# A change to a kernel

A Trainium2 kernel in raw Bass. Each change is traced through the code before it is run; then its result is given, and at the end why.

## The inputs

From the reference program:

~~~python
D_MODEL = 1024
BATCH = 1
SEQ = 1024
DEPTH = 1
CONV_CH = D_MODEL // 2
CONV_WIDTH = 31
DA_HEADS = 4
DA_HEAD_DIM = 64
DA_V_DIM = 2 * DA_HEAD_DIM
ATTN_W = DA_HEADS * DA_V_DIM
N_BRANCH = 2
COL_CONV = 2 * CONV_CH
COL_Q = DA_HEADS * 2 * DA_HEAD_DIM
COL_K = DA_HEADS * 2 * DA_HEAD_DIM
COL_V = ATTN_W
COL_GATE = N_BRANCH * D_MODEL
IN_COLS = COL_CONV + COL_Q + COL_K + COL_V + COL_GATE
N_GROUPS = 4
EXPERTS_PER_GROUP = 8
N_EXPERTS = N_GROUPS * EXPERTS_PER_GROUP
TOP_K_IN_GROUP = 2
D_EXPERT = D_MODEL // 2
Q_BLOCK = 128
ROW_BLOCK = 128
EPS = 1e-6
HEAD_DIM = 64
RWKV_HEADS = 4
RWKV_N = 64
RWKV_W = RWKV_HEADS * RWKV_N
RWKV_DECAY_RANK = 64
RWKV_AAA_RANK = 64
RWKV_GATE_RANK = 128
RWKV_LN_EPS = 64e-5
MLSTM_HEADS = 4
MLSTM_DV = 64
MLSTM_DK = 32
MLSTM_W = MLSTM_HEADS * MLSTM_DV
MLSTM_CONV = 4
MLSTM_CHUNK = 64
GATE_SOFTCAP = 15.0
SWA_Q_HEADS = 4
SWA_KV_HEADS = 2
SWA_WINDOW = 128
SWA_W = SWA_Q_HEADS * HEAD_DIM
SWA_KV_W = SWA_KV_HEADS * HEAD_DIM
FOX_HEADS = 4
def setup_inputs(seed=0):
    out = dict(first_inputs(seed))
    for name, value in second_inputs(seed + 1).items():
        if name != "x":
            out[name + "_2"] = value
    return out
def setup_inputs(seed=0):
    import zlib
    import numpy as np
    out = dict(_drawn_inputs(seed))
    spreads = {}
    factors = {'lambda_q1': 3.038,
     'b_router_group': 3.118,
     'b_router_expert': 3.335,
     'rwkv_w_up_2': 4.029,
     'rwkv_ln_b_2': 6.377,
     'mlstm_conv_b_2': 4.361,
     'mlstm_b_i_2': 8.0,
     'swa_sinks_2': 42.885,
     'ffn_conv_b_2': 5.223}
    for name, (base, spread) in spreads.items():
        noise = np.random.default_rng([zlib.crc32(name.encode()), seed]).standard_normal(out[name].shape)
        drawn = base * np.exp(spread * noise) if base else spread * noise
        out[name] = jnp.asarray(drawn.astype(out[name].dtype))
    for name, factor in factors.items():
        out[name] = (out[name] * factor).astype(out[name].dtype)
    return out
~~~

## The kernel

This version passes the check below. Parts that the changes do not touch are left out, as marked.

~~~python
import math
from contextlib import ExitStack
import numpy as np
import concourse.bass as bass
from concourse import mybir
F32 = mybir.dt.float32
F32R = mybir.dt.float32r
I32 = mybir.dt.int32
U32 = mybir.dt.uint32
ACT = mybir.ActivationFunctionType
ALU = mybir.AluOpType
AX = mybir.AxisListType.X
P = 128
S = 1024
D = 1024
NT = S // P
KT = D // P
HALF = 512
EPS = 1e-6
NEG = -1e30
CONV_CH, TAPS = 512, 31
CT = CONV_CH // P
HEADS, HD, VD = 4, 64, 128
LAM_INIT = 0.8 - 0.6 * math.exp(0.0)
GROUPS, EPG = 4, 8
EXPERTS = GROUPS * EPG
DE = 512
FT = DE // P
ROWS = 2 * S + EXPERTS * P
BLOCKS = ROWS // P
# ... lines 31 to 36 left out
FFT = DFF // P
# ... lines 38 to 68 left out
    for table, names in (("shape_consts", [n for n in parts if n not in for_mixers + for_rwkv]), ("mixer_consts", for_mixers),
                         ("rwkv_consts", for_rwkv)):
# ... lines 71 to 77 left out
CONST_PLACES = shape_constants()[1]
# ... lines 79 to 94 left out
class Kernel:
    def __init__(self, nc, A, out, ctx):
        self.nc, self.A, self.out, self.ctx = nc, A, out, ctx
        self.ps = ctx.enter_context(nc.psum_tensor("banks", [P, 8, HALF], F32))
# ... lines 99 to 104 left out
        self.row_squares = self.sb(self.ctx, "row_squares", [P, NT])
# ... lines 106 to 108 left out
        self.ident_r, self.causal_r, self.causal_t_r = (self.sb(self.ctx, f"{name}_r", [P, P], F32R) for name in ("ident", "causal", "causal_t"))
    def sem(self, name):
        self.sems.append(self.nc.alloc_semaphore(name))
        return self.sems[-1]
# ... lines 113 to 116 left out
    def sb(self, scope, name, shape, dt=F32, side=None):
        return scope.enter_context(self.nc.sbuf_tensor(name, shape, dt, side=side))
    def dram(self, name, shape, dt=F32):
        return self.nc.dram_tensor(name, shape, dt).ap()
    def const(self, name):
        table, a, b = CONST_PLACES[name]
        return self.tables[table][:, a:b]
    def vec(self, name, j=0, n=1):
        tile, row, _ = self.vplaces[name]
        return self.vectors[:, tile * P + row + j:tile * P + row + j + n]
# ... lines 127 to 129 left out
    nc, A = K.nc, K.A
    tiles = vector_places()[1]
    x_landed = [K.sem(f"x_landed{h}") for h in range(2)]
    zeroed, landed, const_landed = K.sem("rows_zeroed"), K.sem("rows_landed"), K.sem("const_landed")
    turned, lam_landed, lam_dot, lam_exp = K.sem("rows_turned"), K.sem("lam_landed"), K.sem("lam_dot"), K.sem("lam_exp")
    squared, meaned, rooted = K.sem("n1_squared"), K.sem("n1_meaned"), K.sem("n1_rooted")
    loads = 0
    with ExitStack() as scope, nc.Block() as block:
        rows = K.sb(scope, "vector_rows", [P, tiles, P])
# ... lines 139 to 141 left out
        exps = K.sb(scope, "lam_exps", [P, 2])
        junk = K.sb(scope, "n1_junk", [P, D])
        ss = K.row_squares
# ... lines 145 to 157 left out
        def _(sp):
            sp.dma_start(K.tables["shape_consts"][:], A["shape_consts"]).then_inc(const_landed, 16)
            for j, name in enumerate(("lambda_q1", "lambda_q2", "lambda_k1", "lambda_k2")):
                sp.dma_start(lam4[:, j, :], A[name].to_broadcast([P, HD])).then_inc(lam_landed, 16)
            sp.wait_ge(zeroed, 1)
            for dst, src in sources:
                sp.dma_start(dst, src).then_inc(landed, 16)
        @block.tensor
        def _(pe):
            pe.wait_ge(const_landed, 16)
            pe.wait_ge(landed, 16 * len(sources))
            for t in range(tiles):
                mm = nc.tensor.transpose(K.ps[:, 0, t * P:(t + 1) * P], rows[:, t, :], K.const("ident"))
            mm.then_inc(turned, 1)
# ... lines 172 to 208 left out
def norm_and_turn(K, tag, x, gain, hi, lo, room, landed=None, keep=None):
    nc = K.nc
    squared, meaned, rooted, rated, begun = (K.sem(f"{tag}_{n}") for n in ("squared", "meaned", "rooted", "rated", "begun"))
    scaled, turned, gained, rounded = (K.sem(f"{tag}_{n}") for n in ("scaled", "turned", "gained", "rounded"))
    with ExitStack() as scope, nc.Block() as block:
        junk = None if landed is None else K.sb(scope, f"{tag}_junk", [P, D])
        ss = K.row_squares
# ... lines 216 to 221 left out
            def _(sp):
                sp.dma_start(keep.rearrange("(t p) d -> p t d", p=P), x[:]).then_inc(x_kept, 16)
                sp.wait_ge(x_kept, 16)
# ... lines 225 to 236 left out
            def scale(t, b):
                act.wait_ge(turned, t + 1)
                act.sem_inc(begun, 1)
                nc.scalar.activation(xn[:, b, :], x[:, t, :], ACT.Copy, scale=rstd[:, bass.ds(t, 1)]).then_inc(scaled, 1)
# ... lines 241 to 289 left out
        self.K, self.x, self.rstd, self.gain, self.hi, self.lo, self.xn = K, x, rstd, gain, hi, lo, xn
        self.whole = whole.rearrange("p b (k n) -> p b k n", k=KT)
        self.scaled, self.turned, self.gained, self.rounded, self.parted = (K.sem(f"{tag}_{n}") for n in
            ("scaled", "turned", "gained", "rounded", "parted"))
    def scale(self, act, t):
        if t >= 2:
            act.wait_ge(self.turned, t - 1)
        self.K.nc.scalar.activation(self.xn[:, t % 2, :], self.x[:, t, :], ACT.Copy, scale=self.rstd[:, t:t + 1]).then_inc(self.scaled, 1)
# ... lines 298 to 338 left out
        mm = self.K.nc.tensor.matmul
# ... lines 340 to 357 left out
        self.y, self.junk, self.weights, self.dest, self.results, self.keep = y, junk, weights, dest, results, keep
        self.SLOTS = y.shape[1]
        self.gathered = [K.sem(f"{tag}_gathered{t}") for t in range(NT)]
        self.added, self.squared, self.meaned, self.rooted, self.rated = (K.sem(f"{tag}_{n}") for n in
            ("added", "squared", "meaned", "rooted", "rated"))
# ... lines 363 to 395 left out
    def add(self, dve, t):
        dve.wait_ge(self.gathered[t], 32)
        for c in range(2):
            last = self.K.nc.vector.scalar_tensor_tensor(self.x[:, t, :], self.y[:, t % self.SLOTS, c, :], self.weights[:, t, c:c + 1],
                                                         self.x[:, t, :], ALU.mult, ALU.add)
            if c == 0:
                dve.drain()
        last.then_inc(self.added, 1)
    def mean(self, dve, q):
        pair = self.rstd[:, 2 * q:2 * q + 2]
        dve.wait_ge(self.squared, q + 1)
        self.K.nc.vector.tensor_scalar(pair, pair, 1.0 / D, EPS, ALU.mult, ALU.add).then_inc(self.meaned, 1)
# ... lines 408 to 434 left out
def project_columns(K, tag, weight, h_hi, h_lo, units, slabs, norm, gates=None, stores=None, beside=None):
    nc = K.nc
    stores = stores or {}
    U, C = len(units), KT * len(slabs)
    w_in = weight.rearrange("o (k p) n -> p (o k) n", p=P)
    widths = [max(at + n for _, n, at in pieces) for pieces, _ in slabs]
    landed = [K.sem(f"{tag}_landed{b}") for b in range(2)]
    rounded, split, projected, chunked, kept, gates_kept = (K.sem(f"{tag}_{n}") for n in
        ("rounded", "split", "projected", "chunked", "kept", "gates_kept"))
    SLOTS = 4
    stored = [K.sem(f"{tag}_stored{b}") for b in range(SLOTS)] if stores else []
    with ExitStack() as scope, nc.Block() as block:
        w = K.sb(scope, f"{tag}_w", [P, 2, KT * P])
        w_hi = K.sb(scope, f"{tag}_w_hi", [P, 2, KT * P], F32R)
        w_lo = K.sb(scope, f"{tag}_w_lo", [P, 2, KT * P], F32R)
# ... lines 450 to 575 left out
        def _(pool):
            norm.on_gpsimd(pool)
            for n, m in enumerate(sizes):
                pool.wait_ge(rounded, n + 1)
                nc.gpsimd.tensor_tensor(w_lo[:, n % 2, 0:m], w[:, n % 2, 0:m], w_hi[:, n % 2, 0:m].bitcast(F32), ALU.subtract) \
                    .then_inc(split, 1)
# ... lines 582 to 594 left out
def project_first(K, h_hi, h_lo, x, conv, qkv, gates, norm):
    nc = K.nc
    PAD = TAPS - 1
    A_UNITS, SLABS, B_UNITS, SLOTS = 2 * CT, 3, 2 * KT, 4
    GROUPS_QK, WIDTH = 4 * HEADS, 2 * HALF
# ... lines 600 to 607 left out
    landed = [K.sem(f"p_landed{b}") for b in range(2)]
    stored = [K.sem(f"p_stored{b}") for b in range(SLOTS)]
    rounded, split, projected, chunked, kept, gated, convolved = (K.sem(f"p_{n}") for n in
        ("rounded", "split", "projected", "chunked", "kept", "gated", "convolved"))
# ... lines 612 to 627 left out
        w_hi = K.sb(scope, "p_w_hi", [P, 2, KT * P], F32R)
        w_lo = K.sb(scope, "p_w_lo", [P, 2, KT * P], F32R)
        stage = K.sb(scope, "p_stage", [P, SLOTS, HALF])
        c_rstd = K.sb(scope, "cn_rstd", [P, S])
        ss = K.sb(scope, "qk_ss", [P, NT, GROUPS_QK])
# ... lines 633 to 781 left out
        def _(pool):
            for n in range(CHUNKS_BEFORE + B_UNITS):
                pool.wait_ge(rounded, n + 1)
                nc.gpsimd.tensor_tensor(w_lo[:, n % 2, 0:size(n)], w[:, n % 2, 0:size(n)], w_hi[:, n % 2, 0:size(n)].bitcast(F32),
                                        ALU.subtract).then_inc(split, 1)
# ... lines 787 to 802 left out
            def scale(t):
                place = qkv[:, t, 0:WIDTH].rearrange("p (g n) -> p g n", g=GROUPS_QK)
                tt(place, place, rstd[:, t, :].unsqueeze(2).to_broadcast([P, GROUPS_QK, HD]), ALU.mult).then_inc(q_scaled, 1)
# ... lines 806 to 849 left out
def group_norm_and_turn(K, tag, src, groups, gain, dst, gate=None):
# ... lines 851 to 853 left out
    squared, summed, meaned, rooted, scaled, turned, kept = (K.sem(f"{tag}_{n}") for n in
        ("squared", "summed", "meaned", "rooted", "scaled", "turned", "kept"))
    with ExitStack() as scope, nc.Block() as block:
        sq = K.sb(scope, f"{tag}_sq", [P, 2, width])
        ss = K.sb(scope, f"{tag}_ss", [P, NT, groups])
# ... lines 859 to 861 left out
        def _(act):
            with act.Fori(0, NT // 2) as i:
                for b in range(2):
                    act.wait_ge(summed, i * 2 + (b + 1))
                    nc.scalar.activation(sq[:, b, :], src[:, i * 2 + b, :], ACT.Square).then_inc(squared, 1)
            act.wait_ge(meaned, 1)
            nc.scalar.activation(rstd[:], ss[:], ACT.Sqrt).then_inc(rooted, 1)
# ... lines 869 to 882 left out
            def scale(t, b):
                dve.wait_ge(turned, t + 1)
                nc.vector.tensor_tensor(
                    xn[:, b, :].rearrange("p (g n) -> p g n", g=groups),
                    src[:, bass.ds(t, 1), :].rearrange("p o (g n) -> p (o g) n", g=groups),
                    rstd[:, bass.ds(t, 1), :].rearrange("p o g -> p (o g)").unsqueeze(2).to_broadcast([P, groups, size]),
                    ALU.mult).then_inc(scaled, 1)
# ... lines 890 to 917 left out
def part_rows(K, tag, jobs, slots=None):
    nc = K.nc
    rounded, split = K.sem(f"{tag}_rounded"), K.sem(f"{tag}_split")
    with ExitStack() as scope, nc.Block() as block:
        hi, lo = slots or (K.sb(scope, f"{tag}_{part}", [P, 2, S], F32R) for part in ("hi", "lo"))
        count = hi.shape[1]
        stored = [K.sem(f"{tag}_stored{b}") for b in range(count)]
        @block.scalar
        def _(act):
            for n, (src, _, _) in enumerate(jobs):
                if n >= count:
                    act.wait_ge(stored[n % count], 32 * (n // count))
                nc.scalar.activation(hi[0:src.shape[0], n % count, :], src, ACT.Copy).then_inc(rounded, 1)
        @block.vector
        def _(dve):
            for n, (src, _, _) in enumerate(jobs):
                m = src.shape[0]
                dve.wait_ge(rounded, n + 1)
                nc.vector.tensor_tensor(lo[0:m, n % count, :], src, hi[0:m, n % count, :].bitcast(F32), ALU.subtract).then_inc(split, 1)
        @block.sync
        def _(sp):
            for n, (src, to_hi, to_lo) in enumerate(jobs):
                sp.wait_ge(split, n + 1)
                sp.dma_start(to_hi, hi[0:src.shape[0], n % count, :].bitcast(F32)).then_inc(stored[n % count], 16)
                sp.dma_start(to_lo, lo[0:src.shape[0], n % count, :].bitcast(F32)).then_inc(stored[n % count], 16)
            for b in range(count):
                sp.wait_ge(stored[b], 32 * len(range(b, len(jobs), count)))
CHUNKS = [(half, j, max(half * HALF, j * P), (half + 1) * HALF - max(half * HALF, j * P))
          for half in range(2) for j in range(4 * (half + 1))]
def soft_attention(K, tag, q_tiles, k_tiles, values, v_col, dv, o, paired, exps_room, turned_room, decay=None):
    nc = K.nc
    pairs = q_tiles.shape[1]
# ... lines 950 to 958 left out
    kept = [K.sem(f"{tag}_kept{x}") for x in range(outs)]
    k_made, q_made, k_split, q_split, filled, scored, peaked, exped, combined, turned, weighed, finished = (K.sem(f"{tag}_{n}") for n in
        ("k_made", "q_made", "k_split", "q_split", "filled", "scored", "peaked", "exped", "combined", "turned", "weighed", "finished"))
    shared = K.sem(f"{tag}_shared")
    decay_landed = [K.sem(f"{tag}_decay_landed{i}") for i in range(pairs)] if decay is not None else None
    with ExitStack() as scope, nc.Block() as block:
# ... lines 965 to 990 left out
            def _(pool):
                pool.wait_ge(filled, 1)
                for i in range(pairs):
                    for x in range(2):
                        if i >= 2:
                            pool.wait_ge(scored, last_score(i - 2, x))
                        pool.dma_start(k2[(1 - x) * HD:(1 - x) * HD + 2, slot(i, x), :], decay[2 * i + x]).then_inc(decay_landed[i], 16)
# ... lines 998 to 1063 left out
        def _(act):
# ... lines 1065 to 1073 left out
            def exps(u, x):
# ... lines 1075 to 1078 left out
                nc.scalar.activation(exps_of(u, x), score_bank(x, (t + 1) * P).rearrange("p (j n) -> p j n", n=P), ACT.Exp, bias=low[:, x, t:t + 1],
                                     accum_out=mass[:, x, t:t + 1]).then_inc(exped, 1)
# ... lines 1081 to 1180 left out
def merge_branches(K, gates, conv, o, room, merged):
    nc, A = K.nc, K.A
# ... lines 1183 to 1187 left out
    landed = [K.sem(f"m_landed{b}") for b in range(2)]
    gate_landed = [K.sem(f"m_gate_landed{b}") for b in range(RING)]
    (rounded, split, projected, gated, conv_rounded, conv_split, squared, summed, meaned, rooted, scaled, turned, gained, o_rounded,
     o_split) = (K.sem(f"m_{n}") for n in ("rounded", "split", "projected", "gated", "conv_rounded", "conv_split", "squared", "summed",
                                           "meaned", "rooted", "scaled", "turned", "gained", "o_rounded", "o_split"))
    with ExitStack() as scope, nc.Block() as block:
        w_hi = K.sb(scope, "m_w_hi", [P, 2, CT * P], F32R)
        w_lo = K.sb(scope, "m_w_lo", [P, 2, CT * P], F32R)
# ... lines 1196 to 1199 left out
        ss = K.sb(scope, "m_ss", [P, NT, HEADS])
# ... lines 1201 to 1236 left out
                    last = nc.tensor.transpose(K.ps[:, 4 + t % 2, j * P:(j + 1) * P], o[:, t, j * P:(j + 1) * P], K.const("ident"))
# ... lines 1238 to 1264 left out
        def _(pool):
            for n in range(2 * C):
                pool.wait_ge(rounded, n + 1)
                nc.gpsimd.tensor_tensor(w_lo[:, n % 2, :], w[:, n % 2, :], w_hi[:, n % 2, :].bitcast(F32), ALU.subtract).then_inc(split, 1)
        @block.vector
        def _(dve):
            tt = nc.vector.tensor_tensor
            def times_gate(n, h):
# ... lines 1273 to 1277 left out
                if branch == 0:
                    tt(merged[:, c, tokens], bank, g[:, n % RING, tokens], ALU.mult).then_inc(gated, 1)
                else:
                    tt(g[:, n % RING, tokens], bank, g[:, n % RING, tokens], ALU.mult)
                    dve.drain()
                    tt(merged[:, c, tokens], merged[:, c, tokens], g[:, n % RING, tokens], ALU.add).then_inc(gated, 1)
            def scale(t):
                place = o[:, t, :].rearrange("p (g n) -> p g n", g=HEADS)
                tt(place, place, rstd[:, t, :].unsqueeze(2).to_broadcast([P, HEADS, P]), ALU.mult).then_inc(scaled, 1)
            def times_gain(t):
# ... lines 1288 to 1290 left out
                tt(whole[:, t % 2].rearrange("p (k n) -> p k n", n=P), K.ps[:, 4 + t % 2, :].rearrange("p (k n) -> p k n", n=P),
                   K.head_gain[:].unsqueeze(2).to_broadcast([P, HEADS, P]), ALU.mult).then_inc(gained, 1)
            def rest(t):
                dve.wait_ge(o_rounded, t + 1)
                tt(o_lo[:, :, t * P:(t + 1) * P], whole[:, t % 2].rearrange("p (k n) -> p k n", n=P), o_hi[:, :, t * P:(t + 1) * P].bitcast(F32), ALU.subtract).then_inc(o_split, 1)
            for k in range(CT):
                dve.wait_ge(conv_rounded, k + 1)
                tt(conv_lo[:, k, :], conv[:, k, :], conv_hi[:, k, :].bitcast(F32), ALU.subtract).then_inc(conv_split, 1)
            for t in range(NT):
                dve.wait_ge(squared, t + 1)
                nc.vector.tensor_reduce(ss[:, t, :], sq[:, t % 2, :].rearrange("p (g n) -> p g n", g=HEADS), AX, ALU.add).then_inc(summed, 1)
            dve.drain()
            nc.vector.tensor_scalar(ss[:], ss[:], 1.0 / P, EPS, ALU.mult, ALU.add).then_inc(meaned, 1)
            dve.wait_ge(rooted, 1)
            nc.vector.reciprocal(rstd[:], rstd[:])
            dve.drain()
            scale(0)
            scale(1)
            for n in range(2 * C):
                if 1 <= n <= NT:
                    rest(n - 1)
                for h in range(2):
                    times_gate(n, h)
                dve.drain()
                if n < NT:
                    times_gain(n)
# ... lines 1317 to 1412 stand in the diff
        self.K = K
        self.ring = K.sb(scope, "e_ring", [P, self.SLOTS, D])
        self.landed = [K.sem(f"e_landed{s}") for s in range(self.SLOTS)]
    def expert(self, sp, expert_of_block, n):
        return sp.value_load(expert_of_block[0:1, bass.ds(n, 1)], min_val=0, max_val=EXPERTS - 1)
    def load(self, sp, name, e, slots, free=None, split=None):
        weight = self.K.A[name][0][bass.ds(e, 1)]
        for j, slot in enumerate(slots):
            if split is not None:
                sp.wait_ge(split, free + j)
            if name == "w_down_e":
                dst, src = self.ring[:, slot, :], weight.rearrange("e (p k) n -> p (e k) n", k=FT)[:, j, :]
            else:
                dst = self.ring[:, slot, :].rearrange("p (k n) -> p k n", k=2)
                src = weight.rearrange("e (p k) n -> p (e k) n", k=KT)[:, 2 * j:2 * j + 2, :]
            sp.dma_start(dst, src).then_inc(self.landed[slot], 16)
def clear_results(K, results, nothing, cleared):
# ... lines 1430 to 1432 left out
    with nc.Block() as block:
        @block.vector
        def _(dve):
            nc.vector.memset(nothing[:], 0.0).then_inc(zeroed, 1)
        @block.sync
        def _(sp):
            sp.wait_ge(zeroed, 1)
            width = nothing.shape[1]
            sp.dma_start(results[sure * P:ROWS].rearrange("(p b) (c d) -> p (b c) d", p=P, d=width),
                         nothing[:].unsqueeze(1).to_broadcast([P, (BLOCKS - sure) * D // width, width])).then_inc(cleared, 16)
def choose_experts(K, logits, weights, dest, expert_of_block, pairs, table, experts):
    nc = K.nc
    owned = K.sem("c_owned")
    exped, peaked, chosen, counted, placed, zeroed, cleared, scattered = (K.sem(f"c_{n}") for n in
        ("exped", "peaked", "chosen", "counted", "placed", "zeroed", "cleared", "scattered"))
    with ExitStack() as scope, nc.Block() as block:
        sb = lambda name, shape, dt=F32: K.sb(scope, f"c_{name}", shape, dt)
        gpeak, gexp, gmass = sb("gpeak", [P, NT]), sb("gexp", [P, NT, GROUPS]), sb("gmass", [P, NT])
        ghot, g_pick = sb("ghot", [P, NT, GROUPS]), sb("g_pick", [P, NT])
        mine, part = sb("mine", [P, NT, EPG]), sb("part", [P, NT, EPG])
# ... lines 1453 to 1455 left out
        both = sb("both", [P, NT, EXPERTS])
# ... lines 1457 to 1549 left out
        def _(sp):
            sp.wait_ge(owned, 1)
            first, second = (experts.expert(sp, expert_of_block, n) for n in range(2))
            experts.load(sp, "w_gate_e", first, range(4))
            experts.load(sp, "w_up_e", first, range(4, 8))
            experts.load(sp, "w_gate_e", second, range(8, 12))
        @block.scalar
        def _(act):
            act.wait_ge(peaked, 1)
            nc.scalar.activation(gexp[:], gexp[:], ACT.Exp).then_inc(exped, 1)
            act.wait_ge(peaked, 2)
            nc.scalar.activation(gap[:], gap[:], ACT.Exp).then_inc(exped, 1)
# ... lines 1562 to 1564 left out
            nc.tensor.matmul(K.ps[:, 0, 0:NT * EXPERTS], K.const("before"), both[:].rearrange("p t e -> p (t e)"),
                             start=True, stop=False, skip_group_check=True)
# ... lines 1567 to 1582 left out
def run_experts(K, rows, table, expert_of_block, pairs, results, experts, cleared):
    nc, A = K.nc, K.A
    SLOTS, PARTS, LEAD = ExpertWeights.SLOTS, 8, 4
    gathered = [K.sem(f"e_gathered{b}") for b in range(2)]
    stored = [K.sem(f"e_stored{b}") for b in range(2)]
# ... lines 1588 to 1592 left out
    with ExitStack() as scope, nc.Block() as block:
# ... lines 1594 to 1597 left out
        w_hi, w_lo = (K.sb(scope, f"e_w_{part}", [P, PARTS, D], F32R) for part in ("hi", "lo"))
# ... lines 1599 to 1842 left out
        def _(dve):
            with dve.Fori(0, NT // 2) as i:
                for b in range(2):
                    dve.wait_ge(turned, i * 2 + (b + 1))
                    nc.vector.tensor_copy(stage[:, b, :], src[:, i * 2 + b, :]).then_inc(staged, 1)
# ... lines 1848 to 1859 left out
        def _(act):
            act.sem_inc(kept, 2)
            with act.Fori(0, NT // 2) as i:
                for b in range(2):
                    act.wait_ge(turned, i * 2 + (b + 3))
                    nc.scalar.activation(dst[:, :, bass.ds((i * 2 + b) * P, P)],
                                         K.ps[:, b, 0:tiles * P].rearrange("p (k n) -> p k n", n=P), ACT.Copy) \
                        .then_inc(kept, 1)
# ... lines 1868 to 2032 left out
        def _(sp):
            for up in range(2):
                sp.dma_start(w[:, up], w_up[:, :, up * DFF:up * DFF + P]).then_inc(landed[up], 16)
            with sp.Fori(1, FFT) as j:
                for up in range(2):
                    off = sp.snap(j * P + up * DFF)
                    sp.wait_ge(split, j * 2 + (up - 1))
                    sp.dma_start(w[:, up], w_up[:, :, bass.ds(off, P)]).then_inc(landed[up], 16)
# ... lines 2041 to 2232 left out
        def _(sp):
            with sp.Fori(0, 2) as i:
                for x in range(2):
                    row = sp.snap((i * 2 + x) * dk)
                    sp.wait_ge(weighed, i * N + (NT * x + 1))
                    sp.dma_start(qh[0:dk, x, :], q_rows[bass.ds(row, dk), :]).then_inc(loaded[x], 16)
                    sp.dma_start(kh[0:dk, x, :], k_rows[bass.ds(row, dk), :]).then_inc(loaded[x], 16)
# ... lines 2240 to 2702 left out
def rwkv_chunks(K, zm, W, scratch, y):
# ... lines 2704 to 2709 left out
    with ExitStack() as scope, nc.Block() as block:
# ... lines 2711 to 2724 left out
        def side(e):
# ... lines 2726 to 2737 left out
        def _(sp):
            sp.wait_ge(cleared, 1)
            for c in range(4):
                sp.dma_start(solve[chunk_rows(c), :, chunk_rows(c)],
                             scratch["inverse"].rearrange("(c u) t s -> c t u s", c=4)[c]).then_inc(solve_loaded, 16)
            sp.wait_ge(solve_loaded, 64)
# ... lines 2744 to 2829 left out
        def _(act):
            copy = lambda out, src, scale=1.0: nc.scalar.activation(out, src, ACT.Copy, scale=scale)
# ... lines 2832 to 2908 left out
def rwkv_finish(K, y, W, out):
    nc = K.nc
    eps = 64e-5
    summed, centred, squared, meaned, rooted = (K.sem(f"rf_{n}") for n in ("summed", "centred", "squared", "meaned", "rooted"))
    with ExitStack() as scope, nc.Block() as block:
# ... lines 2914 to 2918 left out
        def _(pe):
            for n, src in enumerate((y, sq)):
                if n:
                    pe.wait_ge(squared, 1)
                for j in range(2):
                    for h in range(2):
                        mm = nc.tensor.matmul(K.ps[:, 4 * n + 2 * j + h, :], K.const("pair"), src[:, j, h * HALF:(h + 1) * HALF],
# ... lines 2926 to 2928 left out
        def _(dve):
# ... lines 2930 to 2933 left out
            nc.vector.tensor_scalar(var[:], banks(4), 1.0 / 64, eps, ALU.mult, ALU.add).then_inc(meaned, 1)
            dve.wait_ge(rooted, 1)
            nc.vector.reciprocal(var[:], var[:])
# ... lines 2937 to 2939 left out
            for j in range(2):
                nc.vector.tensor_scalar(y[:, j, :], y[:, j, :], K.vec("rwkv_ln_w_2", j), K.vec("rwkv_ln_b_2", j), ALU.mult, ALU.add)
            dve.drain()
            nc.vector.tensor_tensor(y[:], y[:], W["bonus"][:], ALU.add)
            dve.drain()
            nc.vector.tensor_tensor(out, y[:], W["g"][:], ALU.mult)
        @block.scalar
        def _(act):
            act.wait_ge(centred, 1)
            nc.scalar.activation(sq[:], y[:], ACT.Square).then_inc(squared, 1)
            act.wait_ge(meaned, 1)
            nc.scalar.activation(var[:], var[:], ACT.Sqrt).then_inc(rooted, 1)
def first_block(K, x, weights, dest):
    x_dram = K.A["x"].rearrange("o s d -> (o s) d")
# ... lines 2954 to 2989 stand in the diff
    R = {name: K.dram(name, (RW, S)) for name in ("fox_q", "fox_k", "swa_q", "swa_k", "mlstm_o")}
    R["values"], R["band"] = K.dram("mixer_values", (S, 3 * RW)), K.dram("window_band", (4, 3 * P))
    mlstm = {f"{r}_{part}": K.dram(f"mlstm_{r}_{part}", (P, S)) for r in "qk" for part in both}
    decay, mlstm["rise"] = K.dram("fox_decay", (4, 2, S)), K.dram("mlstm_rise", (4, 2, S))
    scratch = {n: K.dram(f"rwkv_{n}", (P, CHUNK, CHUNK)) for n in ("minus", "inverse")}
    targets = {name: [[(R[name][j * P:(j + 1) * P], slice(0, P))] for j in range(2)] for name in ("fox_q", "fox_k", "swa_q", "mlstm_o")}
    targets["swa_k"] = [[(R["swa_k"][(2 * g + r) * HD:(2 * g + r + 1) * HD], slice(g * HD, (g + 1) * HD)) for g in range(2) for r in range(2)]]
    targets["values"] = R["values"]
    with ExitStack() as scope:
        sb = lambda name, shape: K.sb(scope, name, shape)
        gates = sb("z_gates", [P, 3, S])
        Z = {"mlstm": sb("z_mlstm", [P, 2, 3 + S]), "gates": gates[0:4]}
        K.tables["rwkv_consts"] = sb("rwkv_table", [P, K.A["rwkv_consts"].shape[1]])
        with ExitStack() as inner:
            z, zm = K.sb(inner, "z_rwkv", [P, 8, 1 + S]), x
            Z["rwkv"] = z
            W = {"kk": K.sb(inner, "rwkv_kk", [P, 2, S]), "whole": K.sb(inner, "rwkv_whole", [P, 2, S // CHUNK])}
# ... lines 3007 to 3009 left out
                def _(dve):
                    nc.vector.memset(Z["mlstm"][:, :, 0:3], 0.0)
                @block.sync
                def _(sp):
                    sp.dma_start(K.tables["rwkv_consts"][:], K.A["rwkv_consts"]).then_inc(table_landed, 16)
                    sp.wait_ge(table_landed, 16)
            units, slabs, stores = mixer_columns(Z, targets)
            with ExitStack() as shadow:
                beside = RwkvGates(K, shadow, z, zm, W, scratch)
                gathered = z[:].rearrange("p j n -> p (j n)")[:, 0:8 * D].rearrange("p (t c n) -> p t c n", c=2, n=D)
                norm = CombinedNorm(K, "n3", x, K.row_squares, K.vec("norm_mix_pre_2", 0, KT), h_hi, h_lo, W["kk"][:], gates[:, 0:2, :],
                                    gathered, gates[:, 2, :], *combining)
                project_columns(K, "z", K.A["w_in_2"], h_hi, h_lo, units, slabs, norm, gates=Z["gates"], stores=stores, beside=beside)
            h_scope.close()
# ... lines 3024 to 3038 left out
        with ExitStack() as fox_scope:
# ... lines 3040 to 3048 left out
            exps = [[tiles_of(gates[:, 0, :]), tiles_of(gates[:, 1, :])], [tiles_of(gates[:, 2, :]), tiles_of(Z["mlstm"][:, 0, 0:S])]]
# ... lines 3050 to 3058 left out
def build(nc, A, out):
    with ExitStack() as ctx:
# ... lines 3061 to 3063 left out
        h_scope, y_scope = ctx.enter_context(ExitStack()), ctx.enter_context(ExitStack())
        with ExitStack() as scope:
            x = K.sb(scope, "x_first", [P, NT, D])
            weights, dest = K.sb(scope, "weights", [P, NT, 2]), K.sb(scope, "dest", [P, 2 * NT], I32)
            load_vectors(K, x, A["x"].rearrange("o s d -> (o s) d"))
            results = first_block(K, x, weights, dest)
            K.recycle()
            h_hi, h_lo = (K.sb(h_scope, f"h2_{part}", [P, KT, S], F32R, side="right") for part in ("hi", "lo"))
            yT = mixers(K, x, (weights, dest, results, x_kept), h_hi, h_lo, h_scope, y_scope)
        with ExitStack() as scope:
# ... lines 3074 to 3076 left out
            with ExitStack() as inner:
                h_hi, h_lo = (K.sb(inner, f"h3_{part}", [P, KT, S], F32R) for part in ("hi", "lo"))
                norm = RowNorm(K, "n4", x, K.row_squares, K.vec("norm_ffn_pre_2", 0, KT), h_hi, h_lo, y[:, 0:2, :], y[:, 2:4, :])
# ... lines 3080 to 3089 left out
def kernel(**inputs):
# ... lines 3091 to 3096 left out
    for name, a in given.items():
        arrays[f"in_{name}_dram"] = a
        A[name] = nc.dram_tensor(f"in_{name}_dram", a.shape, mybir.dt.from_np(a.dtype), kind="ExternalInput").ap()
# ... lines 3100 to 3103 left out
~~~

## The check

Each version is built for the chip and then run in the instruction-level simulator with its race detector on. The run must end, and the outputs must be finite and agree with the reference within bounds. A version can fail by a data race, a semaphore race, a deadlock, NaN or inf, wrong values, a read of memory that it has not written, or a refusal by the build. The simulator fills memory that was never written with NaN and refuses most reads of bytes that still belong to an earlier tile. The race detector takes semaphore waits and drains, with what follows from them, as order. Queue order serves between TensorE's matmuls and transposes, except in the row-tile case below; on another engine it does not order a compute instruction's write after an earlier compute instruction's read, whatever the distance. It also counts as data races, when nothing orders them, two engines on one PSUM bank and 32-partition quadrant, reads included; two matmuls from different row tiles of one tiling mode into one bank and quadrant; and two Pool instructions in which different Q7 cores both read or both write the same 16 partitions, the cores being counted from each operand's start partition. A wait on an engine's compute instruction covers its earlier compute instructions. Most reads of SBUF or PSUM bytes last written under another tensor's name are refused, padding included.

## Change 1, to the kernel above

~~~diff
--- before.py
+++ after.py
@@ -1317,96 +1317,172 @@
                     if n + 2 < NT:
                         scale(n + 2)
             dve.drain()
-def norm_and_route(K, x, rows, logits):
+def project_and_route(K, srcT, weight, x, src, rows, logits):
     nc, A = K.nc, K.A
     NL = GROUPS + EXPERTS
-    meaned, rooted, scaled, turned, kept, routed, biased = (K.sem(f"r_{n}") for n in
-        ("meaned", "rooted", "scaled", "turned", "kept", "routed", "biased"))
-    landed = K.sem("r_landed")
+    landed, slab_landed = [K.sem(f"wo_landed{b}") for b in range(2)], [K.sem(f"wo_slab_landed{b}") for b in range(2)]
+    x_landed, rounded, split, slab_rounded, slab_split, chunked, projected = (K.sem(f"wo_{n}") for n in
+        ("x_landed", "rounded", "split", "slab_rounded", "slab_split", "chunked", "projected"))
+    added, squared, meaned, rooted, scaled, turned, kept, routed, biased = (K.sem(f"r_{n}") for n in
+        ("added", "squared", "meaned", "rooted", "scaled", "turned", "kept", "routed", "biased"))
+    r_landed = K.sem("r_landed")
     stored = [K.sem(f"r_stored{b}") for b in range(2)]
     with ExitStack() as scope, nc.Block() as block:
+        w, v = K.sb(scope, "wo_w", [P, 2, HALF]), K.sb(scope, "wo_v", [P, 2, HALF])
+        w_hi, w_lo = (K.sb(scope, f"wo_w_{part}", [P, 2, HALF], F32R) for part in ("hi", "lo"))
+        v_hi, v_lo = (K.sb(scope, f"wo_v_{part}", [P, KT, HALF], F32R) for part in ("hi", "lo"))
+        s_hi, s_lo = (K.sb(scope, f"wo_s_{part}", [P, KT, S], F32R) for part in ("hi", "lo"))
         gain = K.sb(scope, "r_gain", [P, D])
         wr = K.sb(scope, "r_w", [P, KT, NL])
         bias = K.sb(scope, "r_bias", [P, NL])
         ss = K.row_squares
-        h2 = K.sb(scope, "r_h2", [P, 2, D])
-        h2T = K.sb(scope, "r_h2T", [P, 2, KT, P])
+        h2, h2T = K.sb(scope, "r_h2", [P, 2, D]), K.sb(scope, "r_h2T", [P, 2, KT, P])
+        junk = srcT[:, 0, :]
+        def tile(t):
+            return slice(t * P, (t + 1) * P)
         @block.sync
         def _(sp):
-            sp.dma_start(gain[:], A["ffn_norm_g"].to_broadcast([P, D])).then_inc(landed, 16)
-            sp.dma_start(wr[:, :, 0:GROUPS], A["w_router_group"].rearrange("o (p k) n -> p (o k) n", p=P)).then_inc(landed, 16)
-            sp.dma_start(wr[:, :, GROUPS:NL], A["w_router_expert"].rearrange("o (p k) n -> p (o k) n", p=P)).then_inc(landed, 16)
-            sp.dma_start(bias[:, 0:GROUPS], A["b_router_group"].to_broadcast([P, GROUPS])).then_inc(landed, 16)
-            sp.dma_start(bias[:, GROUPS:NL], A["b_router_expert"].to_broadcast([P, EXPERTS])).then_inc(landed, 16)
+            for k in range(KT):
+                if k >= 2:
+                    sp.wait_ge(split, 2 * k - 3)
+                sp.dma_start(w[:, k % 2, :], weight[0][tile(k), 0:HALF]).then_inc(landed[k % 2], 16)
+                if k == 0:
+                    sp.dma_start(x[:], src.rearrange("(t p) d -> p t d", p=P)).then_inc(x_landed, 16)
+                if k >= 2:
+                    sp.wait_ge(slab_split, k - 1)
+                sp.dma_start(v[:, k % 2, :], weight[0][tile(k), HALF:D]).then_inc(slab_landed[k % 2], 16)
+            sp.dma_start(gain[:], A["ffn_norm_g"].to_broadcast([P, D])).then_inc(r_landed, 16)
+            sp.dma_start(wr[:, :, 0:GROUPS], A["w_router_group"].rearrange("o (p k) n -> p (o k) n", p=P)).then_inc(r_landed, 16)
+            sp.dma_start(wr[:, :, GROUPS:NL], A["w_router_expert"].rearrange("o (p k) n -> p (o k) n", p=P)).then_inc(r_landed, 16)
+            sp.dma_start(bias[:, 0:GROUPS], A["b_router_group"].to_broadcast([P, GROUPS])).then_inc(r_landed, 16)
+            sp.dma_start(bias[:, GROUPS:NL], A["b_router_expert"].to_broadcast([P, EXPERTS])).then_inc(r_landed, 16)
             for t in range(NT):
                 sp.wait_ge(scaled, t + 1)
-                sp.dma_start(rows[t * P:(t + 1) * P, :], h2[:, t % 2, :]).then_inc(stored[t % 2], 16)
+                sp.dma_start(rows[tile(t), :], h2[:, t % 2, :]).then_inc(stored[t % 2], 16)
             for b in range(2):
-                sp.wait_ge(stored[b], 16 * (NT // 2 + 1))
+                sp.wait_ge(stored[b], 16 * (NT // 2))
+        @block.tensor
+        def _(pe):
+            mm = nc.tensor.matmul
+            def turn_rows(t):
+                b = t % 2
+                pe.wait_ge(scaled, t + 1)
+                if t >= 2:
+                    pe.wait_ge(kept, t - 1)
+                for k in range(KT):
+                    last = nc.tensor.transpose(K.ps[:, 4 + 2 * b + k // 4, (k % 4) * P:(k % 4 + 1) * P], h2[:, b, tile(k)], K.const("ident"))
+                last.then_inc(turned, 1)
+            def route(t):
+                if t == 0:
+                    pe.wait_ge(r_landed, 80)
+                pe.wait_ge(kept, t + 1)
+                if t >= 2:
+                    pe.wait_ge(biased, t - 1)
+                for k in range(KT):
+                    last = mm(K.ps[:, 3, (t % 2) * P:(t % 2) * P + NL], h2T[:, t % 2, k, :], wr[:, k, :], start=(k == 0), stop=(k == KT - 1))
+                last.then_inc(routed, 1)
+            for k in range(KT):
+                pe.wait_ge(split, 2 * k + 2)
+                for t in range(NT):
+                    mm(K.ps[:, t, :], s_hi[:, k, tile(t)], w_hi[:, k % 2, :], start=(k == 0), stop=False)
+                    mm(K.ps[:, t, :], s_hi[:, k, tile(t)], w_lo[:, k % 2, :], start=False, stop=False)
+                    last = mm(K.ps[:, t, :], s_lo[:, k, tile(t)], w_hi[:, k % 2, :], start=False, stop=(k == KT - 1))
+                    if t == NT - 1:
+                        last.then_inc(chunked, 1)
+                    elif k == KT - 1:
+                        last.then_inc(projected, 1)
+            pe.wait_ge(slab_split, KT)
+            for t in range(NT):
+                pe.wait_ge(added, min(t + 1, 3) if t < 3 else NT + t - 2)
+                for k in range(KT):
+                    mm(K.ps[:, t % 3, :], s_hi[:, k, tile(t)], v_hi[:, k, :], start=(k == 0), stop=False)
+                    mm(K.ps[:, t % 3, :], s_hi[:, k, tile(t)], v_lo[:, k, :], start=False, stop=False)
+                    last = mm(K.ps[:, t % 3, :], s_lo[:, k, tile(t)], v_hi[:, k, :], start=False, stop=(k == KT - 1))
+                last.then_inc(projected, 1)
+                if t == 2:
+                    pe.wait_ge(added, NT)
+                if t >= 2:
+                    turn_rows(t - 2)
+                if t >= 3:
+                    route(t - 3)
+            turn_rows(NT - 2)
+            route(NT - 3)
+            turn_rows(NT - 1)
+            route(NT - 2)
+            route(NT - 1)
         @block.scalar
         def _(act):
-            act.sem_inc(kept, 2)
-            act.wait_ge(meaned, 1)
-            nc.scalar.activation(ss[:], ss[:], ACT.Sqrt).then_inc(rooted, 1)
-            with act.Fori(0, NT // 2) as i:
-                for b in range(2):
-                    act.wait_ge(turned, i * 2 + (b + 3))
-                    act.wait_ge(routed, i * 2 + (b + 1))
-                    nc.scalar.activation(h2T[:, b], K.ps[:, 2 * b:2 * b + 2, :].rearrange("p c (k n) -> p (c k) n", n=P),
-                                         ACT.Copy).then_inc(kept, 1)
+            copy = lambda out, src: nc.scalar.activation(out, src, ACT.Copy)
+            for k in range(KT):
+                act.wait_ge(landed[k % 2], 16 * (k // 2 + 1))
+                if k >= 2:
+                    act.wait_ge(chunked, k - 1)
+                copy(w_hi[:, k % 2, :], w[:, k % 2, :]).then_inc(rounded, 1)
+                copy(s_hi[:, k, :], srcT[:, k, :]).then_inc(rounded, 1)
+                act.wait_ge(slab_landed[k % 2], 16 * (k // 2 + 1))
+                copy(v_hi[:, k, :], v[:, k % 2, :]).then_inc(slab_rounded, 1)
+            def keep(t):
+                act.wait_ge(turned, t + 1)
+                if t >= 2:
+                    act.wait_ge(routed, t - 1)
+                copy(h2T[:, t % 2], K.ps[:, 4 + 2 * (t % 2):6 + 2 * (t % 2), :].rearrange("p c (k n) -> p (c k) n", n=P)).then_inc(kept, 1)
+            for t in range(NT):
+                act.wait_ge(added, NT + t + 1)
+                nc.scalar.activation(junk, x[:, t, :], ACT.Square, accum_out=ss[:, t:t + 1])
+                act.drain()
+                act.sem_inc(squared, 1)
+                act.wait_ge(meaned, t + 1)
+                nc.scalar.activation(ss[:, t:t + 1], ss[:, t:t + 1], ACT.Sqrt).then_inc(rooted, 1)
+                if t >= 2:
+                    keep(t - 2)
+            keep(NT - 2)
+            keep(NT - 1)
         @block.vector
         def _(dve):
-            dve.sem_inc(stored[0], 16)
-            dve.sem_inc(stored[1], 16)
-            dve.sem_inc(biased, 2)
-            nc.vector.tensor_scalar(ss[:], ss[:], 1.0 / D, EPS, ALU.mult, ALU.add).then_inc(meaned, 1)
-            dve.wait_ge(rooted, 1)
-            nc.vector.reciprocal(ss[:], ss[:])
-            dve.drain()
-            dve.wait_ge(landed, 80)
-            def scale(t, b, stores):
-                dve.wait_ge(turned, t + 1)
-                dve.wait_ge(stored[b], stores)
+            tt = nc.vector.tensor_tensor
+            for k in range(KT):
+                dve.wait_ge(rounded, 2 * k + 1)
+                tt(w_lo[:, k % 2, :], w[:, k % 2, :], w_hi[:, k % 2, :].bitcast(F32), ALU.subtract).then_inc(split, 1)
+                dve.wait_ge(rounded, 2 * k + 2)
+                tt(s_lo[:, k, :], srcT[:, k, :], s_hi[:, k, :].bitcast(F32), ALU.subtract).then_inc(split, 1)
+                dve.wait_ge(slab_rounded, k + 1)
+                tt(v_lo[:, k, :], v[:, k % 2, :], v_hi[:, k, :].bitcast(F32), ALU.subtract).then_inc(slab_split, 1)
+            dve.wait_ge(x_landed, 16)
+            for t in range(NT):
+                if t == NT - 1:
+                    dve.wait_ge(chunked, KT)
+                else:
+                    dve.wait_ge(projected, t + 1)
+                tt(x[:, t, 0:HALF], x[:, t, 0:HALF], K.ps[:, t, :], ALU.add).then_inc(added, 1)
+            def add(t):
+                dve.wait_ge(projected, NT + t)
+                tt(x[:, t, HALF:D], x[:, t, HALF:D], K.ps[:, t % 3, :], ALU.add).then_inc(added, 1)
+            def mean(t):
+                dve.wait_ge(squared, t + 1)
+                nc.vector.tensor_scalar(ss[:, t:t + 1], ss[:, t:t + 1], 1.0 / D, EPS, ALU.mult, ALU.add).then_inc(meaned, 1)
+            def scale(t):
+                dve.wait_ge(rooted, t + 1)
+                nc.vector.reciprocal(ss[:, t:t + 1], ss[:, t:t + 1])
+                dve.drain()
+                if t == 0:
+                    dve.wait_ge(r_landed, 80)
+                if t >= 2:
+                    dve.wait_ge(turned, t - 1)
+                    dve.wait_ge(stored[t % 2], 16 * (t // 2))
                 nc.vector.scalar_tensor_tensor(
-                    h2[:, b, :].rearrange("q (k p) -> q k p", k=KT), x[:, bass.ds(t, 1), :].rearrange("q o (p k) -> q (o k) p", k=KT),
-                    ss[:, bass.ds(t, 1)], gain[:].rearrange("q (p k) -> q k p", k=KT), ALU.mult, ALU.mult).then_inc(scaled, 1)
-            def add_bias(t, b):
-                dve.wait_ge(routed, t + 3)
-                nc.vector.tensor_tensor(logits[:, t, :], K.ps[:, 4 + b, 0:NL], bias[:], ALU.add).then_inc(biased, 1)
-            for b in range(2):
-                scale(b, b, 16)
-            with dve.Fori(0, NT // 2 - 1) as i:
-                for b in range(2):
-                    scale(i * 2 + (b + 2), b, i * 16 + 32)
-                    add_bias(i * 2 + b, b)
-            for b in range(2):
-                add_bias(NT - 2 + b, b)
-        @block.tensor
-        def _(pe):
-            pe.sem_inc(turned, 2)
-            pe.sem_inc(routed, 2)
-            pe.wait_ge(landed, 80)
-            def turn_rows(t, b):
-                pe.wait_ge(scaled, t + 1)
-                pe.wait_ge(kept, t + 1)
-                for k in range(KT):
-                    mm = nc.tensor.transpose(K.ps[:, 2 * b + k // 4, (k % 4) * P:(k % 4 + 1) * P],
-                                             h2[:, b, k * P:(k + 1) * P], K.const("ident"))
-                mm.then_inc(turned, 1)
-            def route(t, b):
-                pe.wait_ge(kept, t + 3)
-                pe.wait_ge(biased, t + 1)
-                for k in range(KT):
-                    mm = nc.tensor.matmul(K.ps[:, 4 + b, 0:NL], h2T[:, b, k, :], wr[:, k, :], start=(k == 0), stop=(k == KT - 1))
-                mm.then_inc(routed, 1)
-            turn_rows(0, 0)
-            with pe.Fori(0, NT // 2 - 1) as i:
-                for b in range(2):
-                    turn_rows(i * 2 + (b + 1), 1 - b)
-                    route(i * 2 + b, b)
-            turn_rows(NT - 1, 1)
-            for b in range(2):
-                route(NT - 2 + b, b)
+                    h2[:, t % 2, :].rearrange("q (k p) -> q k p", k=KT), x[:, t, :].rearrange("q (p k) -> q k p", k=KT),
+                    ss[:, t:t + 1], gain[:].rearrange("q (p k) -> q k p", k=KT), ALU.mult, ALU.mult).then_inc(scaled, 1)
+            def add_bias(t):
+                dve.wait_ge(routed, t + 1)
+                tt(logits[:, t, :], K.ps[:, 3, (t % 2) * P:(t % 2) * P + NL], bias[:], ALU.add).then_inc(biased, 1)
+            for t in range(NT):
+                add(t)
+                mean(t)
+                scale(t)
+                if t >= 4:
+                    add_bias(t - 4)
+            for t in range(NT - 4, NT):
+                add_bias(t)
 class ExpertWeights:
     SLOTS = 12
     def __init__(self, K, scope):
@@ -2954,36 +3030,36 @@
     rows, results = K.dram("expert_rows", (S, D)), K.dram("expert_results", (ROWS, D))
     table = K.dram("expert_table", (ROWS, 1), I32)
     gates = K.dram("branch_gates", (2, D, S))
-    with ExitStack() as right, ExitStack() as scope:
-        nothing, cleared = K.sb(scope, "nothing", [P, 256]), K.sem("e_cleared")
-        with ExitStack() as inner:
-            conv = K.sb(inner, "conv", [P, CT, S])
-            qkv = K.sb(inner, "qkv", [P, NT, 3 * HALF])
-            with ExitStack() as h_scope:
-                h_hi, h_lo = (K.sb(h_scope, f"h1_{part}", [P, KT, S], F32R, side="right") for part in ("hi", "lo"))
-                norm = RowNorm(K, "n1", x, K.row_squares, K.vec("attn_norm_g", 0, KT), h_hi, h_lo, qkv[:, 0:2, 0:D],
-                               conv[:, 0:2, :])
-                project_first(K, h_hi, h_lo, x, conv, qkv, gates, norm)
-            clear_results(K, results, nothing, cleared)
-            qkT, o = x, qkv[:, :, 0:HALF]
-            with ExitStack() as exps_scope:
-                exps = K.sb(exps_scope, "da_exps", [P, 2, NT, P])
-                room = lambda n: qkv[:, :, HALF + n * P:HALF + (n + 1) * P]
-                soft_attention(K, "da", qkT[:, 0:HEADS], qkT[:, HEADS:2 * HEADS], qkv, 2 * HALF, VD, o, True,
-                               [[exps[:, b], room(2 + b)] for b in range(2)], [[room(b)] for b in range(2)])
-            merged = K.sb(right, "merged", [P, KT, S], side="right")
-            merge_branches(K, gates, conv, o, x, merged)
-        project_and_add(K, "wo", merged, KT, K.A["w_out"], None, x, None, src=x_dram, out=None, squares=True)
-    with ExitStack() as scope:
-        logits = K.sb(scope, "logits", [P, NT, GROUPS + EXPERTS])
-        expert_of_block = K.sb(scope, "expert_of_block", [P, BLOCKS + 2], I32)
-        pairs = K.sb(scope, "pairs", [P, 1], I32)
-        norm_and_route(K, x, rows, logits)
-        with ExitStack() as inner:
-            experts = ExpertWeights(K, inner)
-            choose_experts(K, logits, weights, dest, expert_of_block, pairs, table, experts)
-            run_experts(K, rows, table, expert_of_block, pairs, results, experts, cleared)
-    return results
+    with ExitStack() as outer:
+        nothing, cleared = K.sb(outer, "nothing", [P, 256]), K.sem("e_cleared")
+        with ExitStack() as right:
+            with ExitStack() as inner:
+                conv = K.sb(inner, "conv", [P, CT, S])
+                qkv = K.sb(inner, "qkv", [P, NT, 3 * HALF])
+                with ExitStack() as h_scope:
+                    h_hi, h_lo = (K.sb(h_scope, f"h1_{part}", [P, KT, S], F32R, side="right") for part in ("hi", "lo"))
+                    norm = RowNorm(K, "n1", x, K.row_squares, K.vec("attn_norm_g", 0, KT), h_hi, h_lo, qkv[:, 0:2, 0:D],
+                                   conv[:, 0:2, :])
+                    project_first(K, h_hi, h_lo, x, conv, qkv, gates, norm)
+                clear_results(K, results, nothing, cleared)
+                qkT, o = x, qkv[:, :, 0:HALF]
+                with ExitStack() as exps_scope:
+                    exps = K.sb(exps_scope, "da_exps", [P, 2, NT, P])
+                    room = lambda n: qkv[:, :, HALF + n * P:HALF + (n + 1) * P]
+                    soft_attention(K, "da", qkT[:, 0:HEADS], qkT[:, HEADS:2 * HEADS], qkv, 2 * HALF, VD, o, True,
+                                   [[exps[:, b], room(2 + b)] for b in range(2)], [[room(b)] for b in range(2)])
+                merged = K.sb(right, "merged", [P, KT, S], side="right")
+                merge_branches(K, gates, conv, o, x, merged)
+            logits = K.sb(outer, "logits", [P, NT, GROUPS + EXPERTS])
+            project_and_route(K, merged, K.A["w_out"], x, x_dram, rows, logits)
+        with ExitStack() as scope:
+            expert_of_block = K.sb(scope, "expert_of_block", [P, BLOCKS + 2], I32)
+            pairs = K.sb(scope, "pairs", [P, 1], I32)
+            with ExitStack() as inner:
+                experts = ExpertWeights(K, inner)
+                choose_experts(K, logits, weights, dest, expert_of_block, pairs, table, experts)
+                run_experts(K, rows, table, expert_of_block, pairs, results, experts, cleared)
+        return results
 def mixers(K, x, combining, h_hi, h_lo, h_scope, y_scope):
     nc = K.nc
     both = ("hi", "lo")
~~~

### Trace

1. Hunks in order.
- Hunk 1, head: `norm_and_route` becomes `project_and_route`; new `wo_*` and `r_*` semaphores; new SBUF `w`, `v`, `w_hi/lo` (2 slots), `v_hi/lo`, `s_hi/lo`; `junk = srcT[:, 0, :]`.
- Sync: streams both halves of `weight`, reloads `x`, loads router constants, stores `h2`; last wait becomes `16 * (NT // 2)`.
- Tensor: first half into banks 0–7, second half into bank `t % 3`, transposes into banks 4–7, router matmuls into bank 3 at column `(t % 2) * P`.
- Scalar: rounding copies, Square into `ss`, Sqrt, `keep` out of banks 4–7.
- Vector: subtracts, adds into `x`, `mean`, `scale`, `add_bias` out of bank 3. All priming `sem_inc`s are removed.
- Hunk 2: `project_and_add` is removed; `nothing` and `logits` move to `outer`.

2. Does SBUF hold? In KiB per partition, new: `w`, `v` 8; `w_hi/lo` 8; `v_hi/lo` 32; `s_hi/lo` 64; `gain` 4; `wr` 1.125; `h2`, `h2T` 16; `bias` 0.14. Sum 133.3. With `x` 32, `merged` 32, `nothing` 1, `logits` 1.125 the sum is 199.4, against the roughly 208 usable that the Trainium skill, "SBUF — State Buffer", gives. The three `ident_r`-style tiles add 1.5; the constant tables and vectors are sized in lines left out, so the total cannot be formed. `logits` is allocated after `inner` has closed, so the left side stays a stack.

3. Weight ring. `split` gains two per k: `w_lo(k)` makes 2k+1, `s_lo(k)` makes 2k+2. The load at k=2 waits `2 * k - 3` = 1, which is `w_lo(0)`; that waited `rounded` 1, so both readers of slot 0 are done. At k=7 the wait is 11 = `w_lo(5)`, slot 1. `v` at k=2 waits `slab_split` 1 = `v_lo(0)`. Each `landed[b]` thus has one transfer in flight. `w_hi(k)` waits `chunked` k−1, the last matmul of chunk k−2; `w_lo(k)` inherits it through `rounded`. PE waits `2 * k + 2`, then `slab_split` 8. The ring is closed by those waits.

4. Reload of `x`: earlier users are in `merge_branches`, a previous block; the adds wait `x_landed` 16. `r_landed` has five transfers and both waits are for the full 80.

5. First half. `chunked` reaches 8 at (k=7, t=7); `projected` reaches t+1 for t=0..6, total 7. The add of tile 7 waits `chunked` 8, the others `projected` t+1. VectorE reads bank t while PE writes higher banks. Second-half tile t makes `projected` 8+t = `NT + t`, which is the wait in `add(t)`.

6. Second half. `added` is t+1 for first-half adds and 9+t for `add(t)`. Tiles 0, 1, 2 wait 1, 2, 3 for banks 0, 1, 2. Tile 3 waits 9 = `add(0)`, bank 0; tile 7 waits 13 = `add(4)`, bank 1. `pe.wait_ge(added, NT)` at t=2 precedes the first write to banks 4–7 and the first `route`, so first-half reads of banks 3–7 are over.

7. Square into `junk`. It overwrites `srcT[:, 0, :]`; it waits `added` 9+t, a VectorE count covering `s_lo(0)`, which itself waited on the `s_hi(0)` copy. `act.drain()` stands before `sem_inc(squared)` and between successive writes. `ss` column t passes Square, `meaned`, `rooted`, reciprocal, drain, in order. Earlier reads of `ss` lie in earlier blocks.

8. Do `h2` and `h2T` slots close? `scale(2)` waits `turned` 1 and `stored[0]` 16, store 0; `scale(7)` waits `turned` 6 and `stored[1]` 48. Final count is 4 × 16 = 64 each, matching the removal of the primed 16. `turn_rows(t)` waits `kept` t−1; `keep(t)` waits `routed` t−1. Transposes alternate banks 4–5 and 6–7, away from the pair being copied.

9. Deadlock? PE trip 2: `turn_rows(0)` needs `scale(0)`, reachable. Trip 3: `turn_rows(1)`, then `route(0)` needs `keep(0)`, issued in ScalarE trip 2 after Sqrt(2), needing `add(2)` and `mean(2)`, available. Trip 5: `route(2)` needs `biased` 1, from VectorE trip 4, after `scale(4)` (`turned` 3, trip 4) and `routed` 1 (trip 3). Trip 7: `route(4)` needs `biased` 3, VectorE trip 6, needing `turned` 5 (trip 6). Tail: `turn_rows(6)`; `route(5)` needs `biased` 4 and `keep(5)` from trip 7, which needs `turned` 6 only; `keep(6)` needs `routed` 5. Every wait has a producer that precedes it.

10. Bank 3. The old code routed into `K.ps[:, 4 + b, 0:NL]`, two banks. The new code writes `K.ps[:, 3, (t % 2) * P:(t % 2) * P + NL]` and reads the same expression in `add_bias`: columns 0–35 and 128–163 of one bank, all 128 partitions. Is `route(t)` ordered with `add_bias(t - 1)`? `route(t)` waits `biased` t−1, which is `add_bias(t - 2)` only; `add_bias(t - 1)` waits `routed` t, which is `route(t - 1)` only.

11. Is there an indirect order? `add_bias(0)` is in VectorE trip 4, after `add(4)` (`projected` 12, PE trip 4 matmuls), `scale(4)` (`turned` 3, `turn_rows(2)`; `rooted` 5; `stored[0]` 32). `route(1)` is issued in PE trip 4 after `turn_rows(2)`, so none of these cover it. `rooted` 5 brings `keep(1)` along, which has no `routed` wait. In the other direction `route(1)` waits `kept` 2 only; `keep(1)` follows Sqrt(3), whose VectorE history ends at `mean(3)`, before `add_bias(0)`. The pair is unordered.

12. The tail repeats it: `route(6)` waits `kept` 7 and `biased` 5 (`add_bias(4)`); that count releases VectorE straight into `add_bias(5)`, whose `routed` 6 is already met, while PE starts `route(6)`. Likewise `route(7)` against `add_bias(6)`. The Trainium skill, "PSUM — Partial Sum Buffer", states that two engines on one bank and quadrant collide even at disjoint columns, and the check counts exactly this as a data race.

13. Values. `start=(k == 0)` in `route` clears bits in bank 3 but not data, and each group finishes before the next opens, so the other slot's logits survive. The `h2` permutation and `wr` layout match: index `p * 8 + k` on both sides. `weight[0][tile(k)]` rows pair with `srcT[:, k, :]`; the layout of `merged` is written in lines left out. Operands are legal: one PSUM input per VectorE instruction, no Pool work added.

14. Weighing. Space looks to fit but is not fully summed, so a refusal is a lesser possibility. No deadlock or semaphore miscount was found. The missing order between `route(1)` writing bank 3 and `add_bias(0)` reading bank 3 follows from the waits themselves, whatever the schedule, and recurs for later tiles. The version is expected to fail by a PSUM bank conflict reported as a data race.

Verdict before the run: it fails with a data race (chance of passing: 4 in 100).

### Result

The version failed with a data race.

~~~text
PsumBankConflict: PSUM bank conflict (core 0): DVE READ(banks) and the earlier PE WRITE(banks) both use PSUM bank 3, partitions 0-31, and nothing orders them: the earlier instruction is PE instruction #3175 and engine DVE is only synchronized with PE instructions through #3167.
Prior Instruction I-6203 :  PE Matmult out=[dt.float32@banks_set+1664:[[4096, 128], [1, 36]]] in=[dt.float32@r_w_set+252:[[288, 128], [1, 36]], dt.float32@r_h2T_set+1920:[[2048, 128], [1, 128]]] start_tensor_calc=False stop_tensor_calc=True tile_size=(128, 128) tile_position=(0, 0)  update:S[r_routed]++1
Current Instruction I-6622 : DVE TensorTensor wait:S[r_routed]>=1 out=[dt.float32@logits_set:[[288, 128], [1, 36]]] in=[dt.float32@banks_set+1536:[[4096, 128], [1, 36]], dt.float32@r_bias_set:[[36, 128], [1, 36]]] op=AluOpType.add  update:S[r_biased]++1
~~~

## Trying a fix

Step 11 found it: offset 1536 is `add_bias(0)`, offset 1664 `route(1)`, both in bank 3. PE #3167, eight before #3175, is the last transpose of `turn_rows(2)`. All other banks being occupied in this layout, `route(t)` is here made to wait for `add_bias(t - 1)`, tail included.

~~~diff
--- before.py
+++ after.py
@@ -1377,6 +1377,6 @@
                     pe.wait_ge(r_landed, 80)
                 pe.wait_ge(kept, t + 1)
-                if t >= 2:
-                    pe.wait_ge(biased, t - 1)
+                if t >= 1:
+                    pe.wait_ge(biased, t)
                 for k in range(KT):
                     last = mm(K.ps[:, 3, (t % 2) * P:(t % 2) * P + NL], h2T[:, t % 2, k, :], wr[:, k, :], start=(k == 0), stop=(k == KT - 1))
~~~

`biased` t means `add_bias(t - 1)` has read bank 3 before `route(t)` writes it; `routed` orders the other direction. The risk is a deadlock: in trip 4, `add_bias(0)` needs `projected` 12, `turned` 3 and `routed` 1, all issued before `route(1)`, and later trips repeat this. In the tail `route(5)` needs `biased` 5, released by `route(4)`. No space is added; a fault hidden behind the first remains possible. Chance of passing: 88 in 100.

The patched version passed the check.

The pass bears out the missing order and meets the deadlock risk the forecast named; the patched version was not run on a chip. The patch cures the fault with the order one shared bank needs, giving up the overlap of `route(t)` with `add_bias(t - 1)`; the two column slots remain. "All other banks being occupied" is false in the tail: banks 0–2 are idle once `add(7)` is done.

## Why change 1 failed

The Trainium skill, "PSUM — Partial Sum Buffer", sets the rule: two engines on one bank and quadrant need an order, even at disjoint columns. The original `norm_and_route` waited just as far back, for `add_bias(t - 2)`, but separate banks, `4 + b`, protected it.

A chip would be harmed whenever the two overlap in time: the page reports `PSUM_COLLISION`, status 1004, and mostly wrong reads (not run).

The trace in hindsight. Steps 10 and 11 decided it, naming the unordered pair and `turn_rows(2)` as the last PE work covered.

Step 9 is false in "needs `turned` 6 only": `keep(5)` also waits `routed` 4, and ScalarE trip 7 first waits `added` 16 and `meaned` 8. In step 12, "already met" has no wait behind it: `add_bias(4)` waits only `routed` 5, so `biased` 5 can come before `route(5)` ends; the pair named there is unordered all the same.

The space doubt of steps 2 and 14 is settled: the build accepted the kernel. The failing run stopped before the tail pairs of step 12; the patched version orders them by the same wait.

Steps 2 and 13 rested on left-out lines (table sizes, layout of `merged`), steps 4 and 7 on order between blocks.

To carry over. When two alternating PSUM slots are packed into one bank at different columns, check the matmul of slot t+1 against the other engine's read of slot t: a wait on the reader two trips back, by itself, guards only slots in separate banks or quadrants.
